# A change to a kernel

A Trainium2 kernel in raw Bass. Each change is traced through the code before it is run; then its result is given, and at the end why.

## The inputs

From the reference program:

~~~python
D_MODEL = 1024
BATCH = 1
SEQ = 1024
DEPTH = 1
DEC_BATCH = 8
DEC_SEQ = 16
PAST_LEN = 1024
CHUNK = 64
D_MIX = D_MODEL
D_ATTN = D_MIX // 2
D_POOL = D_MIX - D_ATTN
HEAD_DIM = 64
N_Q_HEADS = D_ATTN // HEAD_DIM
N_KV_HEADS = 2
Q_PER_KV = N_Q_HEADS // N_KV_HEADS
D_KV = N_KV_HEADS * HEAD_DIM
WINDOW = 128
WIN_CHUNKS = WINDOW // CHUNK
ROPE_THETA = 10000.0
POOL_WINDOWS = (2, 4, 8, 16)
N_POOL_GROUPS = len(POOL_WINDOWS)
POOL_GROUP = D_POOL // N_POOL_GROUPS
POOL_HIST = max(POOL_WINDOWS) - 1
D_IN = D_ATTN + 2 * D_KV + D_ATTN + D_POOL + D_POOL
LN_EPS = 1e-5
DN_ALPHA = (2 * DEPTH) ** 0.25
DN_BETA = (8 * DEPTH) ** -0.25
NEG_INF = -1e30
kernel_name = "hybrid_swa_sink_pool_streaming_step"
_drawn_inputs = setup_inputs
def setup_inputs(seed: int = 0) -> dict:
    key = jax.random.key(seed)
    ks = jax.random.split(key, 16)
    f32 = jnp.float32
    rows = min(WINDOW, PAST_LEN)
    nrm = lambda k, s, sc: jax.random.normal(k, s, f32) * sc
    w_in = nrm(ks[7], (DEPTH, D_MODEL, D_IN), D_MODEL ** -0.5)
    v0 = D_ATTN + D_KV
    w_in = w_in.at[:, :, v0:v0 + D_KV].multiply(DN_BETA)
    return {
        "x_prompt": nrm(ks[0], (BATCH, SEQ, D_MODEL), 1.0),
        "x_sample": nrm(ks[1], (DEC_BATCH, DEC_SEQ, D_MODEL), 1.0),
        "cache_k": nrm(ks[2], (DEPTH, DEC_BATCH, rows, N_KV_HEADS, HEAD_DIM), 1.0),
        "cache_v": nrm(ks[3], (DEPTH, DEC_BATCH, rows, N_KV_HEADS, HEAD_DIM), DN_BETA),
        "state_pool": nrm(ks[4], (DEPTH, DEC_BATCH, POOL_HIST, D_POOL), 1.0),
        "c_prompt": nrm(ks[5], (BATCH, D_MODEL), 1.0),
        "c_sample": nrm(ks[6], (DEC_BATCH, D_MODEL), 1.0),
        "w_ada": nrm(ks[8], (DEPTH, D_MODEL, 3 * D_MODEL), 0.5 * D_MODEL ** -0.5),
        "b_ada": nrm(ks[9], (DEPTH, 3 * D_MODEL), 0.02),
        "w_in": w_in,
        "attn_sinks": nrm(ks[10], (DEPTH, N_Q_HEADS), 0.5),
        "w_pool": nrm(ks[11], (DEPTH, N_POOL_GROUPS, POOL_GROUP, POOL_GROUP), POOL_GROUP ** -0.5),
        "pool_scale": 1.0 + nrm(ks[12], (DEPTH, D_POOL), 0.1),
        "w_out": nrm(ks[13], (DEPTH, D_MIX, D_MODEL), DN_BETA * D_MIX ** -0.5),
        "ln_g": 1.0 + nrm(ks[14], (DEPTH, D_MODEL), 0.05),
        "ln_b": nrm(ks[15], (DEPTH, D_MODEL), 0.02),
    }
def setup_inputs(seed=0):
    import zlib
    import numpy as np
    out = dict(_drawn_inputs(seed))
    spreads = {}
    factors = {'state_pool': 5.01, 'attn_sinks': 8.0, 'pool_scale': 8.0, 'ln_b': 2.869}
    for name, (base, spread) in spreads.items():
        noise = np.random.default_rng([zlib.crc32(name.encode()), seed]).standard_normal(out[name].shape)
        drawn = base * np.exp(spread * noise) if base else spread * noise
        out[name] = __import__('jax').numpy.asarray(drawn.astype(out[name].dtype))
    for name, factor in factors.items():
        out[name] = (out[name] * factor).astype(out[name].dtype)
    return out
~~~

## The kernel

This version passes the check below. Parts that the changes do not touch are left out, as marked.

~~~python
import concourse.bass as bass
from concourse import mybir
import numpy as np
F32 = mybir.dt.float32
F32R = mybir.dt.float32r
ALU = mybir.AluOpType
ACT = mybir.ActivationFunctionType
AX = mybir.AxisListType
P = 128
D = 1024
SEQ = 1024
NSEQ = 8
LS = 16
TOK = SEQ + NSEQ * LS
KT = D // P
TILES = TOK // P
NCH = 3
CW = TOK // NCH
PW2 = SEQ - 2 * CW
HD = 64
QB = 64
NQ = 16
WIN = 128
HIST = 15
NSP = NSEQ // 2
NSTEP = NQ + NSP
ALPHA = float(2.0 ** 0.25)
EPS = 1e-5
SCALE = HD ** -0.5
UE = HIST + SEQ
UW = UE + NSEQ * (HIST + LS)
UB = (UW + 7) // 8 * 8
ADA = [0, 2, 1, 3, 4, 5]
K_BLK, V_BLK = 0, 1
GA_BLK = [2, 3, 4, 5]
Q_BLK = [6, 7, 8, 9]
GROUPS = [3, 2, 1, 0]
U_BLK = [10 + 2 * GROUPS.index(g) for g in range(4)]
GP_BLK = [11 + 2 * GROUPS.index(g) for g in range(4)]
NBLK = 18
RAW = 4
XS = 6
KVS = 4
def unit_list():
# ... lines 45 to 61 left out
    units.append(("z", GROUPS[3], NCH - 1))
    return units
UNITS = unit_list()
NU = len(UNITS)
BLOCK_OF = {"k": [K_BLK], "v": [V_BLK], "ga": GA_BLK, "q": Q_BLK, "u": U_BLK, "gp": GP_BLK}
def block_of(n):
    kind, j, _ = UNITS[n]
    return BLOCK_OF[kind][j] if kind in BLOCK_OF else None
LAST_UNIT = {block_of(n): n for n in range(NU) if block_of(n) is not None}
FIRST_UNIT = {block_of(n): n for n in reversed(range(NU)) if block_of(n) is not None}
LAST_PROJ = max(LAST_UNIT.values())
FREED_BY_ACT = ("v", "u", "r")
def freed_count(n):
    act = UNITS[n][0] in FREED_BY_ACT
    return act, sum((UNITS[m][0] in FREED_BY_ACT) == act for m in range(n + 1))
def count(kinds, n):
    return sum(UNITS[m][0] in kinds for m in range(n + 1))
def unit_index(kind, j, c):
    return UNITS.index((kind, j, c))
GATES = [n for n in range(NU) if UNITS[n][0] in ("ga", "gp")]
PLACES = [n for n in range(28, LAST_PROJ) if block_of(n) is not None] + [NU - 1] + [NU + m for m in range(1, 2 * TILES)]
SLOTS = {PLACES[4 * s // 3]: [s] for s in range(NSTEP + 2)}
H_ORDER = [(c, g) for pair in ((0, 1), (2, 3)) for c in range(2) for g in pair] + [(2, g) for g in range(4)]
POOL_LOW = [(0, 3), (1, 1), (1, 3), (2, 1), (2, 3)]
ACT_MADE = [(1, 2), (1, 3)]
HX_ORDER = [x for x in H_ORDER if x not in ACT_MADE]
def low_count(c, g):
    return sum((x in POOL_LOW) == ((c, g) in POOL_LOW) for x in H_ORDER[:H_ORDER.index((c, g)) + 1])
def keys_of(i):
    if i >= NQ:
        return WIN, LS
    nk = min(i + 1, 3) * QB
    return min(nk, WIN), max(nk - WIN, 0)
def seconds(i):
    return sum(keys_of(s)[1] > 0 for s in range(i + 1))
def hybrid_step(nc, x_all, cT_d, bT_d, w_ada, w_in, w_out, w_pool, pscale_d, sinkp_d, sinks_d, kcT, vc, kc_tail, vc_tail,
                histT, ln_g, ln_b, ident_d, sel_d, ebc_d, brow_d, cos_d, sin_d,
                y_out, kT_out, vT_out, upT_out, usT_out, kcT_out, vc_out):
    top = [nc.sbuf_base + 31 & ~31]
    def place(name, shape, dt=F32, at=None):
        size = 4
        for s in shape[1:]:
            size *= s
        if at is None:
            at = top[0]
            top[0] = (at + size + 31) & ~31
        return nc.alloc_sbuf_tensor_at(name, shape, dt, offset=at)
    def region(size):
        at = top[0]
        top[0] = (at + size + 31) & ~31
        return at
    r_h = region(2 * KT * TOK * 4)
    h_hi = place("h_hi", [P, KT, TOK], F32R, at=r_h)
# ... lines 115 to 120 left out
    r_q = region(4 * TOK * 4)
    qP = place("qP", [P, NQ, 4, QB], at=r_q)
    qS = place("qS", [P, NSEQ, 4, LS], at=r_q + NQ * 4 * QB * 4)
    xs = place("xs", [P, XS, D], at=r_q)
    wada_late = place("wada_late", [P, KT, 512], at=r_q)
    wada = [place(f"wada{i}", [P, KT, 512], at=r_h + o * TOK * 4) for i, o in enumerate((0, KT, KT // 2, KT + KT // 2))]
    r_a = top[0]
    Vc = place("Vc", [P, NQ, P])
    r_p = top[0]
    assert r_q + XS * D * 4 <= r_p
    Pb = place("Pb", [P, 2, 4, 192])
    PT1 = place("PT1", [P, 512])
    PT2 = place("PT2", [P, 512])
    vT = place("vT", [P, TOK], at=r_p)
    r_k = top[0]
# ... lines 136 to 165 left out
    ident = place("ident", [P, P])
# ... lines 167 to 196 left out
    proj_ps = nc.alloc_psum_tensor("proj_ps", [P, 3, 512], F32)
    s_ps = nc.alloc_psum_tensor("s_ps", [P, 2, 512], F32)
    t_ps = nc.alloc_psum_tensor("t_ps", [P, 2, 512], F32)
    o_ps = nc.alloc_psum_tensor("o_ps", [P, 512], F32)
    sem = nc.alloc_semaphore
    ld_c = sem("ld_c"); ld_id = sem("ld_id"); ld_small = sem("ld_small"); ld_cs = sem("ld_cs"); ld_brow = sem("ld_brow")
    ld_ada = [[sem(f"ld_ada{i}_{h}") for h in range(2)] for i in range(4)]
    ld_late = sem("ld_late")
    ld_x = [sem(f"ld_x{i}") for i in range(XS)]
    ld_w = [sem(f"ld_w{i}") for i in range(RAW)]
    ld_kv = [sem(f"ld_kv{i}") for i in range(KVS)]
    ld_hist = sem("ld_hist"); ld_ln = sem("ld_ln")
    ld_xf = [sem(f"ld_xf{i}") for i in range(2)]
    st_y = [sem(f"st_y{i}") for i in range(2)]
    st_u = sem("st_u"); st_misc = sem("st_misc"); st_k = sem("st_k"); st_v = sem("st_v")
    ada_done = sem("ada_done"); sel_done = sem("sel_done"); xt_done = sem("xt_done"); unit_done = sem("unit_done")
    vt_done = sem("vt_done"); s_done = sem("s_done"); t_done = sem("t_done"); pv_done = sem("pv_done"); y_done = sem("y_done")
    act_step = sem("act_step"); thc_done = sem("thc_done"); xn_done = sem("xn_done"); ada_evac = sem("ada_evac"); xte_hi = sem("xte_hi")
    hhi_done = sem("hhi_done"); whi_done = sem("whi_done"); act_free = sem("act_free"); th_done = sem("th_done")
    exp_done = sem("exp_done"); es_done = sem("es_done"); pt1_done = sem("pt1_done"); mhi_done = sem("mhi_done"); yn_done = sem("yn_done")
    dve_step = sem("dve_step"); c_done = sem("c_done"); stats_done = sem("stats_done"); xte_lo = sem("xte_lo"); mod_done = sem("mod_done")
    hx_done = sem("hx_done"); hlo_v = sem("hlo_v"); dve_free = sem("dve_free"); rope_done = sem("rope_done"); mg_done = sem("mg_done")
    d_done = sem("d_done"); max_done = sem("max_done"); p_done = sem("p_done"); pt2_done = sem("pt2_done"); mix_done = sem("mix_done")
    vte_done = sem("vte_done"); mlo_v = sem("mlo_v"); mlo_p = sem("mlo_p"); r_done = sem("r_done"); g_done = sem("g_done"); wlo_v = sem("wlo_v"); consts_v = sem("consts_v")
    pool_step = sem("pool_step"); rstd_done = sem("rstd_done"); wlo_done = sem("wlo_done"); hlo_p = sem("hlo_p"); sum_done = sem("sum_done")
    yb_done = sem("yb_done")
    def cols(c):
        return slice(CW * c, CW * (c + 1))
    block = nc.Block()
    with block as block:
        @block.sync
        def _(sp):
            sp.dma_start(cT[:], cT_d).then_inc(ld_c, 16)
            def load_ada(a):
                for h in range(2):
                    k = slice(KT // 2 * h, KT // 2 * (h + 1))
                    sp.dma_start(wada[a][:, k, :], w_ada[ADA[a]][:, k, :]).then_inc(ld_ada[a][h], 16)
            def load_x(t):
                if t >= XS:
                    sp.wait_ge(xt_done, 2 * (t - XS + 1))
                sp.dma_start(xs[:, t % XS, :], x_all[t]).then_inc(ld_x[t % XS], 16)
            def load_w(b):
                if b >= RAW:
                    sp.wait_ge(whi_done, b - RAW + 1)
                    sp.wait_ge(wlo_done, b - RAW + 1)
                sp.dma_start(w_raw[:, b % RAW], w_in[b]).then_inc(ld_w[b % RAW], 16)
            def load_w_out(k):
                b = NBLK + k
                sp.wait_ge(whi_done, b - RAW + 1)
                if k < RAW:
                    sp.wait_ge(wlo_done, b - RAW + 1)
                elif k % 2 == 0:
                    sp.wait_ge(wlo_v, (k - RAW) // 2 + 1)
                else:
                    sp.wait_ge(wlo_done, NBLK + (k - RAW) // 2 + 1)
                sp.dma_start(wo_raw[:, b % RAW], w_out[k]).then_inc(ld_w[b % RAW], 16)
            def load_kv(p):
                pair = slice(2 * p, 2 * p + 2)
                sp.dma_start(Ks[:, p], kcT[pair].rearrange("s p t -> p s t")).then_inc(ld_kv[p], 16)
                sp.dma_start(Vs[:, p], vc[pair].rearrange("s p d -> p s d")).then_inc(ld_kv[p], 16)
            def samples_u():
                return uext[:, UE:UW].rearrange("p (s t) -> p s t", t=HIST + LS)
            def load_history(s):
                if s == 0:
                    sp.wait_ge(rope_done, 15)
                else:
                    sp.wait_ge(d_done, s)
                    sp.wait_ge(st_u, 32 * s)
                sp.dma_start(samples_u()[:, :, 0:HIST], histT[GROUPS[s]]).then_inc(ld_hist, 16)
            def store_u(s):
                g = GROUPS[s]
                sp.wait_ge(act_free, freed_count(unit_index("u", g, NCH - 1))[1])
                sp.dma_start(upT_out[g], uext[:, UE - HIST:UE]).then_inc(st_u, 16)
                sp.dma_start(usT_out[g], samples_u()[:, :, LS:HIST + LS]).then_inc(st_u, 16)
            load_ada(0)
            load_x(0)
            sp.dma_start(ident[:], ident_d).then_inc(ld_id, 16)
            sp.dma_start(sel[:], sel_d).then_inc(ld_id, 16)
            sp.dma_start(bT[:], bT_d).then_inc(ld_id, 16)
# ... lines 276 to 328 left out
            store_u(1)
            load_w_out(0)
            load_history(2)
            load_w_out(1)
            store_u(2)
            load_w_out(2)
            load_history(3)
            load_w_out(3)
            store_u(3)
            for k in range(RAW, KT):
                load_w_out(k)
            sp.wait_ge(unit_done, LAST_PROJ + 1)
            sp.dma_start(lnG[:], ln_g.to_broadcast([P, D])).then_inc(ld_ln, 16)
            sp.dma_start(lnB[:], ln_b.to_broadcast([P, D])).then_inc(ld_ln, 16)
            sp.wait_ge(whi_done, NBLK + KT)
            sp.wait_ge(wlo_v, KT // 2)
            sp.wait_ge(wlo_done, NBLK + KT // 2)
            for t in range(TILES):
                if t >= 2:
                    sp.wait_ge(r_done, 2 * (t - 1))
                sp.dma_start(xf[:, t % 2, :], x_all[t]).then_inc(ld_xf[t % 2], 16)
                if t >= 1:
                    sp.wait_ge(yb_done, t)
                    sp.dma_start(y_out[t - 1], yr[:, (t - 1) % 2, :]).then_inc(st_y[(t - 1) % 2], 16)
            last = TILES - 1
            for half in range(2):
                w = slice(512 * half, 512 * (half + 1))
                sp.wait_ge(yb_done, TILES + half)
                sp.dma_start(y_out[last][:, w], yr[:, last % 2, w]).then_inc(st_y[last % 2], 16)
            sp.wait_ge(st_y[0], 16 * (TILES // 2 + 2))
            sp.wait_ge(st_y[1], 16 * (TILES // 2))
            sp.wait_ge(st_k, 16)
            sp.wait_ge(st_v, 16)
            sp.wait_ge(st_u, 32 * 4)
            sp.wait_ge(st_misc, 16 * 2)
        @block.tensor
        def _(pe):
            def ada(a, slices=range(KT)):
# ... lines 367 to 375 left out
                for k in slices:
                    if a < 4 and k % (KT // 2) == 0:
                        pe.wait_ge(ld_ada[a][k // (KT // 2)], 16)
                    g = 32 * (k % 4)
                    mm = pe.matmul(s_ps[g:g + 32, a % 2, :], cpad[:, k, :], w[:, k, :], start=(k < 4), stop=(k >= 4), tile_position=(0, g))
                if slices[-1] == KT - 1:
                    mm.then_inc(ada_done, 1)
            def select(a):
                pe.wait_ge(ada_evac, a + 1)
                if a:
                    pe.wait_ge(mod_done, a)
                for m in range(4):
                    mm = pe.matmul(o_ps[:, 9 * m:9 * m + 9], part[:, a % 2, P * m:P * (m + 1)], sel[:], start=True, stop=True)
                mm.then_inc(sel_done, 1)
            def x_transpose(t):
                pe.wait_ge(xn_done, t + 1)
                if t == 0:
                    pe.wait_ge(ld_id, 48)
                for h in range(2):
                    if t:
                        pe.wait_ge(xte_hi if h else xte_lo, t)
                    for k in range(4):
                        mm = pe.transpose(t_ps[:, h, P * k:P * (k + 1)], xs[:, t % XS, P * (4 * h + k):P * (4 * h + k + 1)], ident[:])
                    mm.then_inc(xt_done, 1)
            def wait_bank(n):
                if n >= 3:
                    act, v = freed_count(n - 3)
                    pe.wait_ge(act_free if act else dve_free, v)
            def unit(n, slices=range(KT)):
# ... lines 405 to 416 left out
                else:
                    b = block_of(n)
                    w = b % 2
                    if n == FIRST_UNIT[b] and slices[0] == 0:
                        pe.wait_ge(whi_done, b + 1)
                        pe.wait_ge(wlo_done, b + 1)
                    if kind == "k":
                        for k in slices:
# ... lines 425 to 438 left out
                if slices[-1] == KT - 1:
                    mm.then_inc(unit_done, 1)
            def v_transposes(m):
                pe.wait_ge(vte_done, m - 1) if m >= 2 else pe.wait_ge(xte_hi if m else xte_lo, TILES)
                if m == 0:
                    pe.wait_ge(act_free, NCH)
                for i in range(4):
                    if m < 4:
                        c = 4 * m + i
                        w = P if c < NQ - 1 else QB
                        mm = pe.transpose(t_ps[0:w, m % 2, P * i:P * (i + 1)], vT[:, QB * c:QB * c + w], ident[:])
                    else:
                        s = 4 * (m - 4) + i
                        mm = pe.transpose(t_ps[0:LS, m % 2, P * i:P * (i + 1)], vT[:, SEQ + LS * s:SEQ + LS * (s + 1)], ident[:])
                mm.then_inc(vt_done, 1)
            def scores(i):
                pe.wait_ge(rope_done, NCH + 3 * NCH + min(QB * i // CW, NCH - 1) + 1)
                if i == 0:
                    pe.wait_ge(ada_evac, 6)
                else:
                    pe.wait_ge(exp_done, i)
                for kv in range(2):
                    r = slice(HD * kv, HD * (kv + 1))
                    if i < NQ:
                        nk = sum(keys_of(i))
                        k0 = QB * (i + 1) - nk
                        for p in range(2):
                            mm = pe.matmul(s_ps[:, kv, 192 * p:192 * p + nk], qP[r, i, 2 * p:2 * p + 2, :],
                                           kT[r, k0:k0 + nk], start=True, stop=True, tile_position=(HD * kv, 0))
                    else:
                        sp_ = i - NQ
                        if kv == 0:
                            pe.wait_ge(ld_kv[sp_], 32)
                        for e in range(2):
                            t0 = SEQ + LS * (2 * sp_ + e)
                            q = qS[r, 2 * sp_ + e, :, :]
                            o = s_ps[HD * e:HD * (e + 1), kv, :]
                            pe.matmul(o[:, 0:WIN], q, Ks[r, sp_, e, :], start=True, stop=True, tile_position=(HD * kv, HD * e))
                            mm = pe.matmul(o[:, WIN:WIN + LS], q, kT[r, t0:t0 + LS], start=True, stop=True, tile_position=(HD * kv, HD * e))
                mm.then_inc(s_done, 1)
            def p_transposes(i):
                pe.wait_ge(p_done, i + 1)
                if i:
                    pe.wait_ge(pt1_done, i)
                    if seconds(i - 1):
                        pe.wait_ge(pt2_done, seconds(i - 1))
                else:
                    pe.wait_ge(vte_done, 6)
                k1, k2 = keys_of(i)
                for j in range(4 if i < NQ else 2):
                    mm = pe.transpose(t_ps[0:k1, 0, P * j:P * (j + 1)], Pb[:, i % 2, j, 0:k1], ident[:])
                    if k2:
                        mm = pe.transpose(t_ps[0:k2, 1, P * j:P * (j + 1)], Pb[:, i % 2, j, WIN:WIN + k2], ident[:])
                mm.then_inc(t_done, 1)
            def values(i):
                pe.wait_ge(pt1_done, i + 1)
                if seconds(i):
                    pe.wait_ge(pt2_done, seconds(i))
                if i:
                    pe.wait_ge(mix_done, i)
                k1, k2 = keys_of(i)
                for kv in range(2):
                    d = slice(HD * kv, HD * (kv + 1))
                    if i < NQ:
                        o = o_ps[d, 0:256]
                        mm = pe.matmul(o, Vc[0:k1, max(i - 2, 0), d], PT1[0:k1, 256 * kv:256 * (kv + 1)], start=True, stop=not k2,
                                       tile_position=(0, HD * kv))
                        if k2:
                            mm = pe.matmul(o, Vc[0:QB, i, d], PT2[0:QB, 256 * kv:256 * (kv + 1)], start=False, stop=True,
                                           tile_position=(0, HD * kv))
                    else:
                        sp_ = i - NQ
                        for e in range(2):
                            o = o_ps[d, HD * e:HD * (e + 1)]
                            w = slice(P * kv + HD * e, P * kv + HD * (e + 1))
                            pe.matmul(o, Vs[:, sp_, e, d], PT1[:, w], start=True, stop=False, tile_position=(0, HD * kv))
                            mm = pe.matmul(o, vnew[0:LS, 2 * sp_ + e, d], PT2[0:LS, w], start=False, stop=True, tile_position=(0, HD * kv))
                mm.then_inc(pv_done, 1)
            def slot(i):
                if 0 <= i - 2 < NSTEP:
                    values(i - 2)
                if 0 <= i - 1 < NSTEP:
                    p_transposes(i - 1)
                if i < NSTEP:
                    scores(i)
            def output_half(t, halves, k):
                for half in halves:
                    o = proj_ps[:, (NU + 2 * t + half) % 3, :]
                    w = slice(512 * half, 512 * (half + 1))
                    pe.matmul(o, m_hi[:, t % 2, k, :], wo_hi[:, k, w], start=(k == 0), stop=False)
                    pe.matmul(o, m_hi[:, t % 2, k, :], wo_lo[:, k, w], start=False, stop=False)
                    mm = pe.matmul(o, m_lo[:, t % 2, k, :], wo_hi[:, k, w], start=False, stop=(k == KT - 1))
                    if k == KT - 1:
                        mm.then_inc(y_done, 1)
            low, high = range(KT // 2), range(KT // 2, KT)
            ada(0)
# ... lines 535 to 558 left out
                     8: [(v_transposes, 4), (v_transposes, 5)], 11: [(ada, 5)]}
            for n in range(3, NU):
                unit(n)
                for f, a in after.get(n, []):
                    f(a)
                for i in SLOTS.get(n, []):
                    slot(i)
            for t in range(TILES):
                pe.wait_ge(mhi_done, t + 1)
                if t == 0:
                    pe.wait_ge(mlo_v, 1)
                    wait_bank(NU)
                    wait_bank(NU + 1)
                    for k in range(KT):
                        pe.wait_ge(whi_done, NBLK + k + 1)
                        pe.wait_ge(wlo_v if k % 2 == 0 else wlo_done, (0 if k % 2 == 0 else NBLK) + k // 2 + 1)
                        output_half(0, (0, 1), k)
                    for i in SLOTS.get(NU, []) + SLOTS.get(NU + 1, []):
                        slot(i)
                    continue
                pe.wait_ge(mlo_p, t)
                for half in range(2):
                    m = 2 * t + half
                    if m < 3:
                        wait_bank(NU + m)
                    else:
                        pe.wait_ge(g_done, m - 2)
                    for k in range(KT):
                        output_half(t, (half,), k)
                    for i in SLOTS.get(NU + m, []):
                        slot(i)
        @block.scalar
        def _(act):
            def normalise(t):
                act.wait_ge(rstd_done, t + 1)
                act.activation(xs[:, t % XS, :], xs[:, t % XS, :], ACT.Identity, bias=nmr[:, t:t + 1], scale=rstd[:, t:t + 1]).then_inc(xn_done, 1)
            def evac_ada(a):
                act.wait_ge(ada_done, a + 1)
                if a >= 2:
                    act.wait_ge(sel_done, min(a - 1, 4))
                act.activation(part[:, a % 2, :], s_ps[:, a % 2, :], ACT.Identity, scale=0.5).then_inc(ada_evac, 1)
            def evac_xt(t):
                if t >= 6:
                    act.wait_ge(xt_done, 2 * t + 1)
                    act.activation(xnT[:, 0:4, P * t:P * (t + 1)], t_ps[:, 0, :].rearrange("p (k t) -> p k t", t=P), ACT.Copy).then_inc(xte_lo, 1)
                act.wait_ge(xt_done, 2 * t + 2)
                act.activation(xnT[:, 4:8, P * t:P * (t + 1)], t_ps[:, 1, :].rearrange("p (k t) -> p k t", t=P), ACT.Copy).then_inc(xte_hi, 1)
            def h_high(c, groups=range(4)):
                for g in groups:
                    if (c, g) in HX_ORDER:
                        act.wait_ge(hx_done, HX_ORDER.index((c, g)) + 1)
                    act.activation(h_hi[:, 2 * g:2 * g + 2, cols(c)], xnT[:, 2 * g:2 * g + 2, cols(c)], ACT.Copy).then_inc(hhi_done, 1)
            def h_ops():
                act.wait_ge(mod_done, 4)
                act.wait_ge(xte_lo, 6)
                act.wait_ge(xte_hi, 6)
                for k in range(KT // 2, KT):
                    x = xnT[:, k, cols(1)]
                    act.activation(x, x, ACT.Identity, bias=shT[:, k, 0:1], scale=s1T[:, k, 0:1]).then_inc(act_step, 1)
                act.wait_ge(act_step, 4)
            def w_high(b):
                act.wait_ge(ld_w[b % RAW], 16 * (b // RAW + 1))
                if b >= 2:
                    act.wait_ge(unit_done, LAST_UNIT[b - 2] + 1)
                act.activation(w_hi[:, b % 2], w_raw[:, b % RAW], ACT.Copy).then_inc(whi_done, 1)
            def evac_unit(n):
                kind, j, c = UNITS[n]
# ... lines 626 to 655 left out
            def slot(i):
                if 0 <= i - 1 < NSTEP:
                    k1, _ = keys_of(i - 1)
                    w = 512 if i - 1 < NQ else 256
                    act.wait_ge(t_done, i)
                    if i >= 2:
                        act.wait_ge(pv_done, i - 1)
                    act.activation(PT1[0:k1, 0:w], t_ps[0:k1, 0, 0:w], ACT.Copy).then_inc(pt1_done, 1)
                if i < NSTEP:
                    act.wait_ge(max_done, i + 1)
                    if i == 0:
                        act.wait_ge(st_v, 16)
                    if i >= 2:
                        act.wait_ge(t_done, i - 1)
                        act.wait_ge(p_done, i - 1)
                    nj, nk = (4 if i < NQ else 2), sum(keys_of(i))
                    act.activation(es[:, i % 2, 0:nj], sdl[:, i % 2, 0:nj], ACT.Exp).then_inc(es_done, 1)
                    for j in range(nj):
                        src = s_ps[:, j // 2, 192 * (j % 2):192 * (j % 2) + nk] if i < NQ else s_ps[:, j, 0:nk]
                        e = act.activation(Pb[:, i % 2, j, 0:nk], src, ACT.Exp, bias=negm[:, i % 2, j:j + 1], scale=SCALE,
                                           accum_out=rs[:, i % 2, j:j + 1])
                    e.then_inc(exp_done, 1)
            def wo_high(k):
                i = NBLK + k
                act.wait_ge(ld_w[i % RAW], 16 * (i // RAW + 1))
                act.activation(wo_hi[:, k, :], wo_raw[:, i % RAW, :], ACT.Copy).then_inc(whi_done, 1)
            def mixed_high(t):
                act.wait_ge(mix_done, 2 * t + 2 if t < TILES - 1 else NSTEP)
                act.wait_ge(dve_free, freed_count(unit_index("z", GROUPS[3], t // 3))[1])
                if t >= 2:
                    act.wait_ge(y_done, 2 * (t - 1))
                act.activation(m_hi[:, t % 2], mixed[:, :, P * t:P * (t + 1)], ACT.Copy).then_inc(mhi_done, 1)
            act.wait_ge(ld_c, 16)
# ... lines 689 to 750 left out
        def _(dve):
            steps = [0]
            def link(ins):
                steps[0] += 1
                ins.then_inc(dve_step, 1)
                dve.wait_ge(dve_step, steps[0])
            def stats(t, src):
                b = t % 2
                dve.bn_stats(bnst[:, b, 0:6], src[:, 0:512])
                link(dve.bn_stats(bnst[:, b, 6:12], src[:, 512:1024]))
                mean_var(t)
            def mean_var(t):
                b = t % 2
                link(dve.bn_aggr(mv[:, b, :], bnst[:, b, :]))
                dve.tensor_scalar(nmu[:, t:t + 1], mv[:, b, 0:1], -1.0, None, ALU.mult)
                dve.tensor_scalar(veps[:, t:t + 1], mv[:, b, 1:2], EPS, None, ALU.add).then_inc(stats_done, 1)
            def x_stats(t):
                dve.wait_ge(ld_x[t % XS], 16 * (t // XS + 1))
                stats(t, xs[:, t % XS, :])
            def evac_xt(t):
                dve.wait_ge(xt_done, 2 * t + 1)
                dve.tensor_copy(xnT[:, 0:4, P * t:P * (t + 1)], t_ps[:, 0, :].rearrange("p (k t) -> p k t", t=P)).then_inc(xte_lo, 1)
            def modulation(a):
                dve.wait_ge(sel_done, a + 1)
                if a == 0:
                    dve.wait_ge(ld_id, 48)
                ci = ADA[a]
                dst = shT if ci < 2 else s1T
                k0 = 4 * (ci % 2)
                dve.scalar_tensor_tensor(dst[:, k0:k0 + 4, :], o_ps[:, 0:36].rearrange("p (k s) -> p k s", s=9), 0.0 if ci < 2 else 1.0,
                                         bT[:, 4 * ci:4 * ci + 4].unsqueeze(2).to_broadcast([P, 4, 9]), ALU.add, ALU.add).then_inc(mod_done, 1)
# ... lines 782 to 795 left out
            def h_samples():
                dve.wait_ge(xte_hi, TILES)
                dve.wait_ge(xte_lo, TILES)
                for k0 in (0, KT // 2):
                    ks = slice(k0, k0 + KT // 2)
                    v = xnT[:, ks, SEQ:TOK].rearrange("p k (s t) -> p k s t", t=LS)
                    link(dve.tensor_tensor(v, v, s1T[:, ks, 1:9].unsqueeze(3).to_broadcast([P, KT // 2, NSEQ, LS]), ALU.mult))
                    dve.tensor_tensor(v, v, shT[:, ks, 1:9].unsqueeze(3).to_broadcast([P, KT // 2, NSEQ, LS]), ALU.add).then_inc(hx_done, 2)
            def h_low(c, groups):
                for g in groups:
                    dve.wait_ge(hhi_done, H_ORDER.index((c, g)) + 1)
                    w = slice(2 * g, 2 * g + 2)
                    dve.tensor_tensor(h_lo[:, w, cols(c)], xnT[:, w, cols(c)], h_hi[:, w, cols(c)].bitcast(F32), ALU.subtract).then_inc(hlo_v, 1)
            def evac_unit(n):
# ... lines 810 to 836 left out
                elif kind in ("ga", "gp"):
                    i = count(("ga", "gp"), n) - 1
                    dve.wait_ge(th_done, i + 1)
                    if n == FIRST_UNIT[GA_BLK[0]]:
                        dve.wait_ge(hlo_p, len(POOL_LOW))
                        dve.wait_ge(hhi_done, 12)
                    dst = mixed[:, j if kind == "ga" else 4 + j, cols(c)]
# ... lines 844 to 849 left out
            def pool_mean(g):
                w = 2 << g
                s, d = (sA, sB) if g % 2 == 0 else (sB, sA)
                dve.wait_ge(sum_done, GROUPS.index(g) + 1)
                link(dve.tensor_tensor(fix[:, 0:w - 1], s[:, HIST:HIST + w - 1], invc[:, 0:w - 1], ALU.mult))
                dve.scalar_tensor_tensor(d[:, w - 1:SEQ], s[:, HIST + w - 1:UE], 1.0 / w, uext[:, HIST + w - 1:UE], ALU.mult, ALU.subtract)
                dve.tensor_tensor(d[:, 0:w - 1], fix[:, 0:w - 1], uext[:, HIST:HIST + w - 1], ALU.subtract)
                def samples(x):
                    return x[:, UE:UW].rearrange("p (s t) -> p s t", t=HIST + LS)[:, :, HIST:]
                dve.scalar_tensor_tensor(d[:, SEQ:TOK].rearrange("p (s t) -> p s t", t=LS), samples(s), 1.0 / w, samples(uext),
                                         ALU.mult, ALU.subtract).then_inc(d_done, 1)
            def evac_v(m):
                dve.wait_ge(vt_done, m + 1)
                if m < 4:
                    if m < 3:
                        dve.tensor_copy(Vc[:, 4 * m:4 * m + 4, :], t_ps[:, m % 2, :].rearrange("p (c d) -> p c d", d=P)).then_inc(vte_done, 1)
                    else:
                        dve.tensor_copy(Vc[:, 12:15, :], t_ps[:, 1, 0:3 * P].rearrange("p (c d) -> p c d", d=P))
                        dve.tensor_copy(Vc[0:QB, 15, :], t_ps[0:QB, 1, 3 * P:4 * P]).then_inc(vte_done, 1)
                else:
                    dve.tensor_copy(vnew[:, 4 * (m - 4):4 * (m - 3), :], t_ps[0:LS, m % 2, :].rearrange("p (c d) -> p c d", d=P)).then_inc(vte_done, 1)
            def mix(i):
                dve.wait_ge(pv_done, i + 1)
                if i < NQ:
                    g = mixed[:, 0:4, QB * i:QB * (i + 1)]
                    dve.scalar_tensor_tensor(g, o_ps[:, 0:256].rearrange("p (j t) -> p j t", t=QB), 0.5, g, ALU.mult, ALU.mult).then_inc(mix_done, 1)
                else:
                    for e in range(2):
                        t0 = SEQ + LS * (2 * (i - NQ) + e)
                        g = mixed[:, 0:4, t0:t0 + LS]
                        last = dve.scalar_tensor_tensor(g, o_ps[:, HD * e:HD * (e + 1)].rearrange("p (j t) -> p j t", t=LS), 0.5, g, ALU.mult, ALU.mult)
                    last.then_inc(mix_done, 1)
            def slot(i):
                if 0 <= i - 2 < NSTEP:
                    mix(i - 2)
                if 0 <= i - 1 < NSTEP and keys_of(i - 1)[1]:
                    k2 = keys_of(i - 1)[1]
                    w = 512 if i - 1 < NQ else 256
                    dve.wait_ge(t_done, i)
                    if i >= 2:
                        dve.wait_ge(pv_done, i - 1)
                    dve.tensor_copy(PT2[0:k2, 0:w], t_ps[0:k2, 1, 0:w]).then_inc(pt2_done, 1)
                if i < NSTEP:
                    b, nk = i % 2, sum(keys_of(i))
                    dve.wait_ge(s_done, i + 1)
                    if i < NQ:
                        nj, sink = 4, nsp
                        src = s_ps[:, :, 0:384].rearrange("p b (r n) -> p b r n", n=192)[:, :, :, 0:nk]
                        out = mxs[:, b, :].rearrange("p (b r) -> p b r", r=2)
                    else:
                        nj, sink = 2, nss
                        src, out = s_ps[:, :, 0:nk], mxs[:, b, 0:2]
                    link(dve.tensor_reduce(out, src, AX.X, ALU.max))
                    link(dve.scalar_tensor_tensor(negm[:, b, 0:nj], mxs[:, b, 0:nj], -SCALE, sink[:, 0:nj], ALU.mult, ALU.min))
                    dve.tensor_tensor(sdl[:, b, 0:nj], negm[:, b, 0:nj], sink[:, 0:nj], ALU.subtract).then_inc(max_done, 1)
                    dve.wait_ge(exp_done, i + 1)
                    dve.wait_ge(es_done, i + 1)
                    link(dve.tensor_tensor(den[:, b, 0:nj], rs[:, b, 0:nj], es[:, b, 0:nj], ALU.add))
                    link(dve.reciprocal(rden[:, b, 0:nj], den[:, b, 0:nj]))
                    p = Pb[:, b, 0:nj, 0:nk]
                    dve.tensor_tensor(p, p, rden[:, b, 0:nj].unsqueeze(2).to_broadcast([P, nj, nk]), ALU.mult).then_inc(p_done, 1)
            def wo_low(k):
                dve.wait_ge(whi_done, NBLK + k + 1)
                dve.tensor_tensor(wo_lo[:, k, :], wo_raw[:, (NBLK + k) % RAW, :], wo_hi[:, k, :].bitcast(F32), ALU.subtract).then_inc(wlo_v, 1)
            link(dve.memset(cpad[:], 0.0))
            dve.memset(mhalf[:], -0.5).then_inc(consts_v, 1)
# ... lines 916 to 953 left out
            for n in range(6, NU):
                if n == 9:
                    dve.wait_ge(ld_small, 16 * 5)
                    dve.tensor_scalar(psc2[:], psc[:], 0.5, None, ALU.mult)
                    dve.tensor_scalar(nsp[:], skp[:], -1.0, None, ALU.mult)
                    link(dve.tensor_scalar(nss[:], sks[:], -1.0, None, ALU.mult))
                kind, j, c = UNITS[n]
                evac_unit(n)
                if kind == "gp" and c == (NCH - 1 if j != GROUPS[3] else 0):
                    pool_mean(j)
                for m in after.get(n, []):
                    evac_v(m)
                if UNITS[n] == ("z", GROUPS[3], 1):
                    dve.wait_ge(mhi_done, 1)
                    dve.tensor_tensor(m_lo[:, 0], mixed[:, :, 0:P], m_hi[:, 0].bitcast(F32), ALU.subtract).then_inc(mlo_v, 1)
                if n == NU - 1:
                    wo_low(0)
                    wo_low(2)
                for i in SLOTS.get(n, []):
                    slot(i)
            for k in range(4, KT, 2):
                wo_low(k)
            for t in range(TILES):
                row = 0 if t < TILES - 1 else 1
                for half in range(2):
                    m = 2 * t + half
                    w = slice(512 * half, 512 * (half + 1))
                    r = yr[:, t % 2, w]
                    dve.wait_ge(y_done, m + 1)
                    if m == 0:
                        dve.wait_ge(act_free, freed_count(unit_index("r", 1, 1))[1])
                        dve.wait_ge(whi_done, NBLK + KT)
                        dve.wait_ge(wlo_done, NBLK + KT // 2)
                    if t >= 2 and half == 0:
                        dve.wait_ge(st_y[t % 2], 16 * (t // 2))
                    dve.tensor_tensor(r, proj_ps[:, (NU + m) % 3, :], gateB[:, row, w], ALU.mult).then_inc(g_done, 1)
                    dve.wait_ge(g_done, m + 1)
                    dve.wait_ge(ld_xf[t % 2], 16 * (t // 2 + 1))
                    dve.scalar_tensor_tensor(r, xf[:, t % 2, w], ALPHA, r, ALU.mult, ALU.add).then_inc(r_done, 1)
                    dve.wait_ge(r_done, m + 1)
                    last = dve.bn_stats(bnst[:, (TILES + t) % 2, 6 * half:6 * half + 6], r)
                    if half:
                        link(last)
                        mean_var(TILES + t)
                        dve.wait_ge(stats_done, TILES + t + 1)
                        if t == 0:
                            dve.wait_ge(ld_ln, 32)
                        r = yr[:, t % 2, :]
                        link(dve.scalar_tensor_tensor(r, r, nmu[:, TILES + t:TILES + t + 1], lnG[:], ALU.add, ALU.mult))
                        dve.wait_ge(rstd_done, TILES + t + 1)
                        for w in [slice(0, D)] if t < TILES - 1 else [slice(0, 512), slice(512, D)]:
                            dve.scalar_tensor_tensor(r[:, w], r[:, w], rstd[:, TILES + t:TILES + t + 1], lnB[:, w], ALU.mult, ALU.add).then_inc(yb_done, 1)
                    for i in SLOTS.get(NU + m, []):
                        slot(i)
        @block.gpsimd
        def _(pool):
            steps = [0]
            def link(ins):
                steps[0] += 1
                ins.then_inc(pool_step, 1)
                pool.wait_ge(pool_step, steps[0])
            def inv_std(t):
                pool.wait_ge(stats_done, t + 1)
                power = pool.tensor_tensor(rstd[:, t:t + 1], veps[:, t:t + 1], mhalf[:], ALU.pow)
                if t < TILES:
                    link(power)
                    power = pool.tensor_tensor(nmr[:, t:t + 1], nmu[:, t:t + 1], rstd[:, t:t + 1], ALU.mult)
                power.then_inc(rstd_done, 1)
            def w_low(b):
                pool.wait_ge(whi_done, b + 1)
                pool.tensor_tensor(w_lo[:, b % 2], w_raw[:, b % RAW], w_hi[:, b % 2].bitcast(F32), ALU.subtract).then_inc(wlo_done, 1)
            def h_low(c, groups=(1, 3)):
                for g in groups:
                    pool.wait_ge(hhi_done, H_ORDER.index((c, g)) + 1)
                    w = slice(2 * g, 2 * g + 2)
                    pool.tensor_tensor(h_lo[:, w, cols(c)], xnT[:, w, cols(c)], h_hi[:, w, cols(c)].bitcast(F32), ALU.subtract).then_inc(hlo_p, 1)
            def window_sums(s, part):
                g = GROUPS[s]
                if s == 0 and part == 0:
                    pool.wait_ge(rope_done, 15)
                    link(pool.memset(uext[:, 0:HIST], 0.0))
                pool.wait_ge(act_free, freed_count(unit_index("u", g, 1 + part))[1])
                if part:
                    pool.wait_ge(ld_hist, 16 * (s + 1))
                elif s:
                    pool.wait_ge(unit_done, unit_index("z", GROUPS[s - 1], NCH - 1) + 1)
                src, lag = uext, 1
                for m in range(g + 1):
                    dst = sA if m % 2 == 0 else sB
                    end = HIST + 2 * CW - (lag - 1)
                    a, b = (end, UW) if part else (2 * lag - 1, end)
                    ins = pool.tensor_tensor(dst[:, a:b], src[:, a:b], src[:, a - lag:b - lag], ALU.add)
                    if m < g or not part:
                        link(ins)
                    src, lag = dst, 2 * lag
                if part:
                    ins.then_inc(sum_done, 1)
# ... lines 1051 to 1060 left out
            h_low(0, (3,))
            inv_std(6)
            inv_std(7)
            inv_std(8)
            h_low(1, (3,))
            h_low(2)
            for b in range(2, NBLK):
                s = (b - 12) // 2 if b < NBLK - 1 else 3
                if b >= 12 and (b % 2 == 0):
                    window_sums(s, 0)
                w_low(b)
                if b >= 12 and (b % 2 == 0):
                    window_sums(s, 1)
            window_sums(3, 0)
            window_sums(3, 1)
            for k in range(1, KT, 2):
                pool.wait_ge(whi_done, NBLK + k + 1)
                pool.tensor_tensor(wo_lo[:, k, :], wo_raw[:, (NBLK + k) % RAW, :], wo_hi[:, k, :].bitcast(F32), ALU.subtract).then_inc(wlo_done, 1)
            for t in range(TILES):
                if t + 1 < TILES:
                    pool.wait_ge(mhi_done, t + 2)
                    pool.tensor_tensor(m_lo[:, (t + 1) % 2], mixed[:, :, P * (t + 1):P * (t + 2)], m_hi[:, (t + 1) % 2].bitcast(F32),
                                       ALU.subtract).then_inc(mlo_p, 1)
                inv_std(TILES + t)
def head_dims():
    return np.concatenate([np.r_[16 * q:16 * q + 16, 32 + 16 * q:32 + 16 * q + 16] for q in range(2)])
def projection_columns():
    perm = head_dims()
    pair = [np.r_[HD * j:HD * (j + 1), HD * (4 + j):HD * (5 + j)] for j in range(4)]
    qpair = [np.r_[HD * j + perm, HD * (4 + j) + perm] for j in range(4)]
    k = 512 + np.r_[perm, HD + perm]
    v = 640 + np.arange(P)
    ga = [768 + p for p in pair]
    pooled = [a for g in GROUPS for a in (1280 + P * g + np.arange(P), 1792 + P * g + np.arange(P))]
    return np.concatenate([k, v, *ga, *qpair, *pooled])
def tables():
    pos = np.concatenate([np.arange(SEQ), np.tile(1024 + np.arange(LS), NSEQ)]).astype(np.float32)
    half = HD // 2
    inv = (10000.0 ** (-np.arange(half) / half)).astype(np.float32)
    ang = (inv[:, None] * pos[None, :]).astype(np.float64)
    perm = head_dims()
    rows = np.r_[perm, perm]
    cos = np.cos(ang).astype(np.float32)[rows % half]
    sin = np.sin(ang).astype(np.float32)[rows % half] * np.where(rows < half, -1.0, 1.0).astype(np.float32)[:, None]
    ident = np.eye(P, dtype=np.float32)
    sel = np.zeros((P, 9), np.float32)
    ebc = np.zeros((P, 2, P), np.float32)
# ... lines 1108 to 1115 left out
def kernel(x_prompt, x_sample, cache_k, cache_v, state_pool, c_prompt, c_sample, w_ada, b_ada, w_in, attn_sinks, w_pool,
# ... lines 1117 to 1119 left out
    A = np.asarray
    cos, sin, ident, sel, ebc = tables()
# ... lines 1122 to 1127 left out
    arrays = {
# ... lines 1129 to 1137 left out
        "sinks_d": np.tile(np.repeat(sinks.reshape(2, 4).T, LS, axis=0), (2, 1)),
# ... lines 1139 to 1155 left out
    args = {n: nc.dram_tensor(n, a.shape, mybir.dt.from_np(a.dtype), kind="ExternalInput").ap() for n, a in arrays.items()}
    args.update({n: nc.dram_tensor(n, s, F32, kind="ExternalOutput").ap() for n, s in outs.items()})
# ... lines 1158 to 1163 left out
    def sample_cache(old, new):
        return np.concatenate([old.reshape(NSEQ, WIN - LS, 2, HD), new[WIN:].reshape(NSEQ, LS, 2, HD)], 1)[None]
# ... lines 1166 to 1170 left out
~~~

## The check

Each version is built for the chip and then run in the instruction-level simulator with its race detector on. The run must end, and the outputs must be finite and agree with the reference within bounds. A version can fail by a data race, a semaphore race, a deadlock, NaN or inf, wrong values, a read of memory that it has not written, or a refusal by the build. The simulator fills memory that was never written with NaN and refuses most reads of bytes that still belong to an earlier tile.

## Change 1, to the kernel above

~~~diff
--- before.py
+++ after.py
@@ -92,6 +92,12 @@
         return WIN, LS
     nk = min(i + 1, 3) * QB
     return min(nk, WIN), max(nk - WIN, 0)
+def packed(i):
+    return 3 <= i < NQ
+POOL_WO = (3,)
+def wo_low_count(k):
+    same = sum((x in POOL_WO) == (k in POOL_WO) for x in range(k + 1))
+    return NBLK + same if k in POOL_WO else same
 def seconds(i):
     return sum(keys_of(s)[1] > 0 for s in range(i + 1))
 def hybrid_step(nc, x_all, cT_d, bT_d, w_ada, w_in, w_out, w_pool, pscale_d, sinkp_d, sinks_d, kcT, vc, kc_tail, vc_tail,
@@ -245,10 +251,8 @@
                 sp.wait_ge(whi_done, b - RAW + 1)
                 if k < RAW:
                     sp.wait_ge(wlo_done, b - RAW + 1)
-                elif k % 2 == 0:
-                    sp.wait_ge(wlo_v, (k - RAW) // 2 + 1)
                 else:
-                    sp.wait_ge(wlo_done, NBLK + (k - RAW) // 2 + 1)
+                    sp.wait_ge(wlo_done if k - RAW in POOL_WO else wlo_v, wo_low_count(k - RAW))
                 sp.dma_start(wo_raw[:, b % RAW], w_out[k]).then_inc(ld_w[b % RAW], 16)
             def load_kv(p):
                 pair = slice(2 * p, 2 * p + 2)
@@ -341,8 +345,8 @@
             sp.dma_start(lnG[:], ln_g.to_broadcast([P, D])).then_inc(ld_ln, 16)
             sp.dma_start(lnB[:], ln_b.to_broadcast([P, D])).then_inc(ld_ln, 16)
             sp.wait_ge(whi_done, NBLK + KT)
-            sp.wait_ge(wlo_v, KT // 2)
-            sp.wait_ge(wlo_done, NBLK + KT // 2)
+            sp.wait_ge(wlo_v, KT - len(POOL_WO))
+            sp.wait_ge(wlo_done, NBLK + len(POOL_WO))
             for t in range(TILES):
                 if t >= 2:
                     sp.wait_ge(r_done, 2 * (t - 1))
@@ -485,6 +489,12 @@
                 else:
                     pe.wait_ge(vte_done, 6)
                 k1, k2 = keys_of(i)
+                if packed(i):
+                    rows = Pb[:, i % 2].rearrange("p j n -> p (j n)")
+                    for m in range(6):
+                        mm = pe.transpose(t_ps[:, m // 4, P * (m % 4):P * (m % 4 + 1)], rows[:, P * m:P * (m + 1)], ident[:])
+                    mm.then_inc(t_done, 1)
+                    return
                 for j in range(4 if i < NQ else 2):
                     mm = pe.transpose(t_ps[0:k1, 0, P * j:P * (j + 1)], Pb[:, i % 2, j, 0:k1], ident[:])
                     if k2:
@@ -499,7 +509,14 @@
                 k1, k2 = keys_of(i)
                 for kv in range(2):
                     d = slice(HD * kv, HD * (kv + 1))
-                    if i < NQ:
+                    if packed(i):
+                        blocks = [(PT1 if m < 4 else PT2)[:, P * (m % 4):P * (m % 4 + 1)] for m in range(3 * kv, 3 * kv + 3)]
+                        first, second = o_ps[d, 0:P], o_ps[d, P:2 * P]
+                        pe.matmul(first, Vc[:, i - 2, d], blocks[0], start=True, stop=False, tile_position=(0, HD * kv))
+                        pe.matmul(first, Vc[0:QB, i, d], blocks[1][0:QB], start=False, stop=True, tile_position=(0, HD * kv))
+                        pe.matmul(second, Vc[:, i - 1, d], blocks[2], start=True, stop=False, tile_position=(0, HD * kv))
+                        mm = pe.matmul(second, Vc[QB:P, i - 3, d], blocks[1][QB:P], start=False, stop=True, tile_position=(QB, HD * kv))
+                    elif i < NQ:
                         o = o_ps[d, 0:256]
                         mm = pe.matmul(o, Vc[0:k1, max(i - 2, 0), d], PT1[0:k1, 256 * kv:256 * (kv + 1)], start=True, stop=not k2,
                                        tile_position=(0, HD * kv))
@@ -571,7 +588,7 @@
                     wait_bank(NU + 1)
                     for k in range(KT):
                         pe.wait_ge(whi_done, NBLK + k + 1)
-                        pe.wait_ge(wlo_v if k % 2 == 0 else wlo_done, (0 if k % 2 == 0 else NBLK) + k // 2 + 1)
+                        pe.wait_ge(wlo_done if k in POOL_WO else wlo_v, wo_low_count(k))
                         output_half(0, (0, 1), k)
                     for i in SLOTS.get(NU, []) + SLOTS.get(NU + 1, []):
                         slot(i)
@@ -885,6 +902,8 @@
                 if 0 <= i - 1 < NSTEP and keys_of(i - 1)[1]:
                     k2 = keys_of(i - 1)[1]
                     w = 512 if i - 1 < NQ else 256
+                    if packed(i - 1):
+                        k2, w = P, 256
                     dve.wait_ge(t_done, i)
                     if i >= 2:
                         dve.wait_ge(pv_done, i - 1)
@@ -967,11 +986,11 @@
                     dve.wait_ge(mhi_done, 1)
                     dve.tensor_tensor(m_lo[:, 0], mixed[:, :, 0:P], m_hi[:, 0].bitcast(F32), ALU.subtract).then_inc(mlo_v, 1)
                 if n == NU - 1:
-                    wo_low(0)
-                    wo_low(2)
+                    for k in range(3):
+                        wo_low(k)
                 for i in SLOTS.get(n, []):
                     slot(i)
-            for k in range(4, KT, 2):
+            for k in range(4, KT):
                 wo_low(k)
             for t in range(TILES):
                 row = 0 if t < TILES - 1 else 1
@@ -983,7 +1002,7 @@
                     if m == 0:
                         dve.wait_ge(act_free, freed_count(unit_index("r", 1, 1))[1])
                         dve.wait_ge(whi_done, NBLK + KT)
-                        dve.wait_ge(wlo_done, NBLK + KT // 2)
+                        dve.wait_ge(wlo_done, NBLK + len(POOL_WO))
                     if t >= 2 and half == 0:
                         dve.wait_ge(st_y[t % 2], 16 * (t // 2))
                     dve.tensor_tensor(r, proj_ps[:, (NU + m) % 3, :], gateB[:, row, w], ALU.mult).then_inc(g_done, 1)
@@ -1073,7 +1092,7 @@
                     window_sums(s, 1)
             window_sums(3, 0)
             window_sums(3, 1)
-            for k in range(1, KT, 2):
+            for k in POOL_WO:
                 pool.wait_ge(whi_done, NBLK + k + 1)
                 pool.tensor_tensor(wo_lo[:, k, :], wo_raw[:, (NBLK + k) % RAW, :], wo_hi[:, k, :].bitcast(F32), ALU.subtract).then_inc(wlo_done, 1)
             for t in range(TILES):
~~~

### Trace

1. The diff, in order.
- New helpers: `packed(i)` (3 <= i < 16), `POOL_WO = (3,)`, `wo_low_count(k)`.
- `load_w_out`: the wait for k >= 4 is now chosen by `POOL_WO` (`wlo_v` or `wlo_done`).
- Sync, before the `xf` loads: `wlo_v` reaches 7, `wlo_done` reaches 19.
- `p_transposes`: packed steps make six 128x128 transposes of flattened `Pb`, into `t_ps` banks 0 and 1.
- `values`: packed steps make four matmuls per kv into `o_ps`, one at tile row 64.
- Tensor queue, t == 0: wait per k changed.
- Vector `slot`: PT2 copy becomes 128 rows by 256 columns.
- Vector `wo_low`: 0, 1, 2 at `NU - 1`, then 4 to 7.
- Vector wait at m == 0: `wlo_done` reaches 19.
- GpSimd: only k = 3.

2. Counts of `wo_low_count`. For k = 0, 1, 2 `same` is 1, 2, 3. For k = 3 it gives 18 + 1 = 19. For k = 4 to 7 it gives 4, 5, 6, 7. The Vector queue issues 0, 1, 2, 4, 5, 6, 7, so its increments of `wlo_v` follow these numbers. GpSimd has 18 `w_low` increments, then one for k = 3, making 19. `KT - len(POOL_WO)` = 7 and `NBLK + len(POOL_WO)` = 19 match the ends.

3. Can a weight slot be reloaded too early? `load_w_out(4)` fills slot 22 % 4 = 2, which held k = 0: it waits for `whi_done` 19 and `wlo_v` 1. k = 5 waits for `wlo_v` 2, k = 6 for 3, and k = 7 for `wlo_done` 19, GpSimd's read of k = 3. Each wait is on the low pass of the slot being replaced. For k < 4 the wait `wlo_done` >= b - 3 is untouched.

4. Does the moved work make a cycle? At `NU - 1` the Vector queue now also runs `wo_low(1)`, waiting for `whi_done` 20, between waits for 19 and 21 that were already there. After the loop, `wo_low(7)` waits for `whi_done` 26. That needs `load_w_out(7)`, which needs GpSimd's k = 3, whose own wait is `whi_done` 22 after `window_sums(3, 1)`. None of these needs the Vector queue's next instruction. The next Vector wait is `y_done` 1, and the Tensor queue reaches that only after its own wait for `whi_done` 26, so the new wait demands nothing that was not already demanded at that point. The Vector queue supplies `wlo_v` 7 before waiting for `y_done`; the Tensor queue can finish tile 0. No cycle.

5. Are the moved readers of `wo_raw` finished before `xf` or `yr` are written? Sync waits for `wlo_v` 7, `wlo_done` 19 and `whi_done` 26 before `xf`. The Vector write of `yr` follows `y_done` 1, which lies behind the Tensor queue's waits for all eight low passes, so completion is carried through semaphores even if the regions overlap. Placement of `wo_lo` is in omitted lines; the k = 1 row is written after `whi_done` 20, later than the already existing write of k = 0 on the same queue.

6. Flattened `Pb`. One half is [128, 4, 192], contiguous, 768 columns, six blocks of 128. Block 0 is j0 n 0..127. Block 1 has j0 n 128..191 in its first 64 columns and j1 n 0..63 in the last 64. Block 2 is j1 n 64..191. Blocks 3 to 5 repeat this for j2, j3. Is every column written? For i = 3, `keys_of` gives (128, 64), nk = 192, and exp plus normalisation cover all four j; i = 15 is the same. `p_done` i + 1 orders it.

7. Transposes. m = 0..3 fill bank 0 columns 0..511; m = 4, 5 fill bank 1 columns 0..255, all 128 partitions. At i = 3 the waits are `pt1_done` 3 and `pt2_done` `seconds(2)` = 1, so both earlier evacuations have ended. At i = 15 they are 15 and 13. The single increment sits on m = 5; the Trainium skill's TensorE page says matmuls complete in program order, so it covers both banks. `return` skips only the replaced loop and its increment.

8. Evacuation. PT1 takes 128 x 512 (k1 = 128). PT2 takes k2 = 128, w = 256 under the same `t_done` and `pv_done` waits; PT2 is [128, 512], so it fits. Step 16 returns to 16 rows by 256, step 2 keeps 64 by 512, and p_transposes(16) waits for `pt2_done` `seconds(15)` = 14. PT1 and PT2 lie in different banks, so the Scalar and Vector reads do not share one.

9. Keys against values, i = 3: k0 = 64, chunks 1, 2, 3. `Vc[:, c]` holds chunks c and c + 1. Block 0 (chunks 1, 2) meets `Vc[:, 1]`. Block 1 rows 0..63 (chunk 3) meet `Vc[0:64, 3]`. Block 2 (chunks 2, 3) meets `Vc[:, 2]`. Block 1 rows 64..127 (j1, chunk 1) meet `Vc[64:128, 0]`, which is chunk 1. At i = 15: `Vc[:, 13]`, `Vc[0:64, 15]`, `Vc[:, 14]`, `Vc[64:128, 12]`. `evac_v(3)` writes all partitions of 12..14 and the first 64 of 15, so the unwritten half of entry 15 is not touched. For kv = 1, m = 3 is in PT1 and 4, 5 in PT2, as the `blocks` expression picks.

10. Output columns: `first` is 0..127 for p = 0, `second` 128..255 for p = 1, the order the old 256-column product gave, so `mix` reads it unchanged.

11. Accumulation flags. `second` starts with start=True, clearing bits over the bank in kv's quadrants. Does that hurt `first`? Its second matmul is already issued and nothing adds to it again. kv = 1 writes other quadrants. The PSUM page's rule on open groups is kept.

12. Tile row 64. Both operands start at partition 64, K = 64, M = 64, output at 0 or 64: position (64, 64·kv) agrees with them. Could it collide with tile row 0 in the same bank and quadrants? The row-0 K = 64 matmul is followed by a full 128-row matmul, which occupies both row halves; only then comes the row-64 one. The following kv = 1 matmul is again 128 rows and in other quadrants. Two disjoint row tiles are thus never adjacent.

13. `PT1`, `PT2` reuse: new copies wait for `pv_done` i - 1, raised on the last matmul of kv = 1, itself a row-64 one in a packed step. This covers the wider read of PT2.

14. Forecast: counts, key chunks and slots all agree. The riskiest new access is the row-64 matmul into `second`; the full-row matmul `pe.matmul(second, Vc[:, i - 1, d], blocks[2], start=True, ...)` before it separates it from the row-0 tile. The expectation is a pass, with slight doubt over how row tiles sharing a bank are checked.

Verdict before the run: it passes the check (chance of passing: 88 in 100).

### Result

The version failed with a data race.

~~~text
PsumBankConflict: PSUM bank conflict (core 0): PE WRITE(o_ps) and the earlier PE WRITE(o_ps) both use PSUM bank 7, partitions 0-31, and nothing orders them: the earlier instruction is PE instruction #1052 and engine PE is only synchronized with PE instructions through #1022. PSUM collision: two Tensor Engine matmuls from different row tiles (stationary operands at SBUF partitions 0 and 64, tiling mode 64x64) write the same PSUM bank quadrant (partitions 0-63 and 0-63) without ordering. The PE array runs different row tiles of one tiling mode concurrently; on trn2 this is NRT error 1004 (PSUM_COLLISION) at 4 or more fp32 columns per matmul and silently wrong sums at 1-2 columns.
Prior Instruction I-1535 :  PE Matmult out=[dt.float32@o_ps_set:[[512, 64], [1, 128]]] in=[dt.float32@PT1_65_set+128:[[512, 64], [1, 128]], dt.float32@Vc_63_set+384:[[2048, 64], [1, 64]]] start_tensor_calc=False stop_tensor_calc=True tile_size=(64, 64) tile_position=(0, 0) 
Current Instruction I-1537 :  PE Matmult out=[dt.float32@o_ps_set+128:[[512, 64], [1, 128]]] in=[dt.float32@PT1_65_set+32896:[[512, 64], [1, 128]], dt.float32@Vc_63_set+131072:[[2048, 64], [1, 64]]] start_tensor_calc=False stop_tensor_calc=True tile_size=(64, 64) tile_position=(64, 0) 
~~~

## Trying a fix

At i = 3, kv = 0, the prior instruction I-1535 is the second matmul into `first`: `Vc[0:QB, i, d]`, tile (0, 0), output columns 0 to 127. The current one, I-1537, is the new `Vc[QB:P, i - 3, d]` matmul with `tile_position=(QB, HD * kv)`, tile (64, 0), columns 128 to 255. Both run in 64x64 mode and write bank 7, partitions 0 to 63. The full-row I-1536 between them is only queue order; it supplies no wait. Disjoint columns do not help either, since the collision goes by bank and quadrant. The row-64 line set it off; kv = 1 repeats it. A completion wait is needed before each row-64 matmul. The four PSUM tensors already take 8 banks, so a separate bank is not free. Across steps, `mix_done` orders the tiles.

~~~diff
--- before.py
+++ after.py
@@ -226,5 +226,5 @@
     vte_done = sem("vte_done"); mlo_v = sem("mlo_v"); mlo_p = sem("mlo_p"); r_done = sem("r_done"); g_done = sem("g_done"); wlo_v = sem("wlo_v"); consts_v = sem("consts_v")
     pool_step = sem("pool_step"); rstd_done = sem("rstd_done"); wlo_done = sem("wlo_done"); hlo_p = sem("hlo_p"); sum_done = sem("sum_done")
-    yb_done = sem("yb_done")
+    yb_done = sem("yb_done"); row_done = sem("row_done")
     def cols(c):
         return slice(CW * c, CW * (c + 1))
@@ -515,5 +515,6 @@
                         pe.matmul(first, Vc[:, i - 2, d], blocks[0], start=True, stop=False, tile_position=(0, HD * kv))
                         pe.matmul(first, Vc[0:QB, i, d], blocks[1][0:QB], start=False, stop=True, tile_position=(0, HD * kv))
-                        pe.matmul(second, Vc[:, i - 1, d], blocks[2], start=True, stop=False, tile_position=(0, HD * kv))
+                        pe.matmul(second, Vc[:, i - 1, d], blocks[2], start=True, stop=False, tile_position=(0, HD * kv)).then_inc(row_done, 1)
+                        pe.wait_ge(row_done, 2 * (i - 3) + kv + 1)
                         mm = pe.matmul(second, Vc[QB:P, i - 3, d], blocks[1][QB:P], start=False, stop=True, tile_position=(QB, HD * kv))
                     elif i < NQ:
~~~

The increment rides on the full-row matmul. Matmuls complete in program order, so the wait covers it and the row-0 matmul before it, for both values of kv. Counts run from 1 at i = 3, kv = 0 to 26 at i = 15, kv = 1, and each increment is issued before its wait, so no deadlock arises. The risks are one more semaphore and a fault the first one hid, likely in the early low passes whose placement is not printed. Chance of passing: 88 in 100.

The patched version passed the check.

The pass confirms that the check accepts the order from `row_done`; the patched version was not run on a chip. The patch cures the fault and keeps the packed steps. It gives up any overlap of a row-64 matmul with the full-row one before it. The message names the row-0 matmul as the prior instruction, so the increment might instead ride on that one. The forecast's "likely in the early low passes" guessed at placements in left-out lines, and no such fault appeared.

## Why change 1 failed

The rule is in the message and on the PSUM page of the Trainium skill: different row tiles must not access one bank at the same time, and software has to synchronize them. Before the change, the matmuls of `values` all sat at tile row 0, and `mix_done` separated the steps.

The PSUM page measured such collisions on trn2. Whether the full-row matmul in between would keep this pair apart on a chip is unclear (not run).

The trace in hindsight. Step 12 reached the exact place and asked the right question. It closed it with "Two disjoint row tiles are thus never adjacent". It is true that the pair is not adjacent, but it was assumed, without a rule, that a matmul in between orders the row tiles. Step 14 then named that same matmul as what separates them.

The printed `values` has no `wait_ge` after the `mix_done` wait at its top, so nothing between the two matmuls was a synchronization.

Step 7's use of program-order completion serves the transposes, where one increment on the last matmul is enough for a reader that waits for it. Without such a wait it does not establish that two row tiles write a bank at separate times. The patched version adds the wait, and there the same reasoning lets one increment on the full-row matmul cover the row-0 matmul before it.

Step 8 words one reason wrongly: `PT1` and `PT2` are SBUF tensors, and it is their sources, the two halves of `t_ps`, that lie in different PSUM banks. Its conclusion holds.

Steps 2, 6 and 9 hold on the counts, the `Pb` column blocks and the match of keys to values.

To carry over. When a change gives a matmul a new tile row, list every matmul of another tile row in the same tiling mode, issued before or after it, that writes the same PSUM bank and quadrants, and look for a wait or an explicit drain that orders the two. An intervening full-row matmul was not accepted as ordering here.
